# A change to a kernel

A Trainium2 kernel in Tile. Each change is traced through the code before it is run; then its result is given, and at the end why.

## The inputs

From the reference program:

~~~python
D_MODEL = 2048
BATCH = 1
SEQ = 256
DEPTH = 1
N_MIXERS = 3
N_MEM = 256
NORM_EPS = 1e-6
SSD_EXPAND = 2
SSD_INNER = SSD_EXPAND * D_MODEL
SSD_HEADDIM = 64
SSD_HEADS = SSD_INNER // SSD_HEADDIM
SSD_STATE = 128
SSD_GROUPS = 8
SSD_CONV = 4
SSD_CHUNK = 128
SSD_CONV_DIM = SSD_INNER + 2 * SSD_GROUPS * SSD_STATE
SSD_IN_DIM = SSD_INNER + SSD_CONV_DIM + 2 * SSD_HEADS
DT_MIN = 1e-3
DT_MAX = 1e-1
MLSTM_HEADS = 8
MLSTM_QK_DIM = D_MODEL // 2
MLSTM_V_DIM = D_MODEL
MLSTM_QK_HEAD = MLSTM_QK_DIM // MLSTM_HEADS
MLSTM_V_HEAD = MLSTM_V_DIM // MLSTM_HEADS
MLSTM_CHUNK = 128
MLSTM_IN_DIM = 2 * MLSTM_QK_DIM + 2 * MLSTM_V_DIM + 4 * MLSTM_HEADS
RG_WIDTH = D_MODEL
RG_BLOCKS = 8
RG_BLOCK_DIM = RG_WIDTH // RG_BLOCKS
RG_CONV = 4
RG_C = 8.0
RG_A_MIN = 0.9
RG_A_MAX = 0.999
XA_HEADS = 4
XA_HEAD_DIM = D_MODEL // XA_HEADS
FFN_DIM = 5632
FFN_CONV = 3
kernel_name = "bidir_hybrid_ssd_mlstm_rglru_trunk"
~~~

The reference program's inputs, by name, type and shape:

~~~text
x: float32 [1, 256, 2048]
mem: float32 [1, 256, 2048]
mem_norm: float32 [2048]
mix_norm: float32 [1, 2048]
xattn_norm: float32 [1, 2048]
xattn_wq: float32 [1, 2048, 2048]
xattn_wkv: float32 [1, 2048, 4096]
xattn_wo: float32 [1, 2048, 2048]
ffn_norm: float32 [1, 2048]
ffn_w_up: float32 [1, 2048, 11264]
ffn_conv_w: float32 [1, 3, 5632]
ffn_conv_b: float32 [1, 5632]
ffn_w_down: float32 [1, 5632, 2048]
ssd_w_in: float32 [1, 2048, 10368]
ssd_conv_w: float32 [1, 4, 6144]
ssd_conv_b: float32 [1, 6144]
ssd_dt_bias: float32 [1, 2, 64]
ssd_a_log: float32 [1, 2, 64]
ssd_d_skip: float32 [1, 64]
ssd_norm: float32 [1, 4096]
ssd_w_out: float32 [1, 4096, 2048]
mlstm_w_in: float32 [0, 2048, 6176]
mlstm_gate_bias: float32 [0, 4, 8]
mlstm_head_norm: float32 [0, 2048]
mlstm_w_out: float32 [0, 2048, 2048]
rglru_w_in: float32 [0, 2048, 4096]
rglru_conv_w: float32 [0, 4, 2048]
rglru_conv_b: float32 [0, 2048]
rglru_gate_w: float32 [0, 2, 8, 256, 512]
rglru_gate_b: float32 [0, 2, 8, 512]
rglru_lambda: float32 [0, 2, 2048]
rglru_w_out: float32 [0, 2048, 2048]
final_norm: float32 [2048]
~~~

## The kernel

This version passes the check below.

~~~python
from contextlib import ExitStack
import concourse.bass as bass
import concourse.tile as tile
from concourse import mybir
from concourse.masks import make_identity
from concourse._compat import with_exitstack
F32 = mybir.dt.float32
F32R = mybir.dt.float32r
AF = mybir.ActivationFunctionType
ALU = mybir.AluOpType
AX = mybir.AxisListType
P = 128
T = 256
D = 2048
INNER = 4096
GROUPS = 8
FFN = 5632
EPS = 1e-6
HEAD_SCALE = 512.0 ** -0.5
PARAM_WIDTHS = [
    ("g_mix", 16), ("g_xa", 16), ("g_ffn", 16), ("g_mem", 16), ("g_ssd", 32), ("dskip", 32),
    ("conv_w", 192), ("conv_b", 48), ("fconv_w", 132), ("fconv_b", 44), ("dt_bias", 1), ("a_log", 1),
]
PARAM_AT = {}
_at = 0
for _n, _w in PARAM_WIDTHS:
    PARAM_AT[_n] = _at
    _at += _w
NPARAM = _at
@with_exitstack
def kernel_body(
    ctx: ExitStack,
    tc: tile.TileContext,
    x: bass.AP,
    mem: bass.AP,
    params: bass.AP,
    final_norm: bass.AP,
    w_in: bass.AP,
    w_out: bass.AP,
    wq: bass.AP,
    wkv: bass.AP,
    wo: bass.AP,
    w_up: bass.AP,
    w_down: bass.AP,
    out: bass.AP,
):
    nc = tc.nc
    const = ctx.enter_context(tc.tile_pool(name="const", bufs=1))
    dram = ctx.enter_context(tc.tile_pool(name="dram", bufs=1, space=bass.MemoryType.DRAM))
    ring_raw = ctx.enter_context(tc.tile_pool(name="ring_raw", bufs=5))
    ring = ctx.enter_context(tc.tile_pool(name="ring", bufs=4))
    unit_pool = ctx.enter_context(tc.tile_pool(name="unit_pool", bufs=11))
    ps_g = ctx.enter_context(tc.tile_pool(name="ps_g", bufs=2, space=bass.MemoryType.PSUM))
    ps_m = ctx.enter_context(tc.tile_pool(name="ps_m", bufs=4, space=bass.MemoryType.PSUM))
    def sb(pool, shape, tag, dtype=F32, **kw):
        return pool.tile(shape, dtype, tag=tag, name=tag, **kw)
    def psum_g():
        return sb(ps_g, [P, 2, 512], "psg")
    def psum_m():
        return sb(ps_m, [P, 512], "psm")
    par = sb(const, [P, NPARAM], "par")
    nc.gpsimd.dma_start(out=par, in_=params)
    def pcol(name, i=0):
        c = PARAM_AT[name] + i
        return par[:, c:c + 1]
    ident = sb(const, [P, P], "ident")
    make_identity(nc, ident)
    ones = sb(const, [P, P], "ones")
    nc.gpsimd.memset(ones, 1.0)
    tri = sb(const, [P, 2, P], "tri")
    nc.gpsimd.memset(tri, 1.0)
    nc.gpsimd.affine_select(out=tri[:, 0, :], in_=tri[:, 0, :], compare_op=ALU.is_ge, fill=0.0,
                            base=0, pattern=[[1, P]], channel_multiplier=-1)
    nc.gpsimd.affine_select(out=tri[:, 1, :], in_=tri[:, 1, :], compare_op=ALU.is_ge, fill=0.0,
                            base=0, pattern=[[-1, P]], channel_multiplier=1)
    def new_unit():
        both = sb(unit_pool, [P, 4, 2, T], "unit", F32R)
        return both[:, :, 0, :], both[:, :, 1, :], both
    def split_scaled(unit, j, src, gcol):
        hi, lo, _ = unit
        nc.scalar.activation(out=hi[:, j, :], in_=src, func=AF.Identity, scale=gcol)
        nc.vector.scalar_tensor_tensor(out=lo[:, j, :], in0=src, scalar=gcol,
                                       in1=hi[:, j, :].bitcast(F32), op0=ALU.mult, op1=ALU.subtract)
    def split_plain(hi, lo, src):
        nc.scalar.copy(out=hi, in_=src)
        nc.vector.tensor_tensor(out=lo, in0=src, in1=hi.bitcast(F32), op=ALU.subtract)
    def load_raw(wv, k0, cols):
        width = sum(n for _, n in cols)
        kc = 1024 // width
        raw = sb(ring_raw, [P, kc, width], "raw")
        at = 0
        for c0, n in cols:
            nc.sync.dma_start(out=raw[:, :, at:at + n], in_=wv[:, k0:k0 + kc, c0:c0 + n])
            at += n
        return raw
    def load_weights(wv, k0, cols, raw=None):
        width = sum(n for _, n in cols)
        kc = 1024 // width
        if raw is None:
            raw = load_raw(wv, k0, cols)
        hi = sb(ring, [P, kc, width], "w_hi", F32R)
        lo = sb(ring, [P, kc, width], "w_lo", F32R)
        split_plain(hi, lo, raw)
        return hi, lo
    def kview(w):
        return w.rearrange("(kt p) n -> p kt n", p=P)
    def gemm_feat(units, wv, cols, k_first=0, first_raw=None):
        width = sum(n for _, n in cols)
        nft = width // P
        kc = 1024 // width
        nk = 4 * len(units)
        ps = psum_g()
        banks = [ps[:, b, :] for b in range((nft + 1) // 2)]
        for k0 in range(0, nk, kc):
            hi, lo = load_weights(wv, k_first + k0, cols, first_raw if k0 == 0 else None)
            for kk in range(kc):
                kt = k0 + kk
                uh = units[kt // 4][0][:, kt % 4, :]
                ul = units[kt // 4][1][:, kt % 4, :]
                for ft in range(nft):
                    dst = banks[ft // 2][:, (ft % 2) * T:(ft % 2 + 1) * T]
                    wh = hi[:, kk, ft * P:(ft + 1) * P]
                    wl = lo[:, kk, ft * P:(ft + 1) * P]
                    first = kt == 0 and ft % 2 == 0
                    last = kt == nk - 1 and (ft % 2 == 1 or ft == nft - 1)
                    nc.tensor.matmul(dst, wh, uh, start=first, stop=False, skip_group_check=True)
                    nc.tensor.matmul(dst, wh, ul, start=False, stop=False, skip_group_check=True)
                    nc.tensor.matmul(dst, wl, uh, start=False, stop=last, skip_group_check=True)
        return banks
    def gemm_feat_wide(units, wv, c0, dst):
        nk = 4 * len(units)
        ps = psum_g()
        for k0 in range(0, nk, 4):
            hi, lo = load_weights(wv, k0, [(c0, 2 * P)])
            for kk in range(4):
                kt = k0 + kk
                unit = units[kt // 4]
                for ft in range(2):
                    fs = slice(ft * P, (ft + 1) * P)
                    nc.tensor.matmul(ps[:, ft, :], hi[:, kk, fs], unit[2][:, kt % 4].rearrange("p s t -> p (s t)"),
                                     start=(kt == 0), stop=False, skip_group_check=True)
                    nc.tensor.matmul(ps[:, ft, :T], lo[:, kk, fs], unit[0][:, kt % 4, :], start=False,
                                     stop=(kt == nk - 1), skip_group_check=True)
        nc.scalar.copy(out=dst, in_=ps[:, :, T:])
        nc.vector.tensor_tensor(out=dst, in0=ps[:, :, :T], in1=dst, op=ALU.add)
    def gemm_tok(units, wv, c0, k_first=0):
        nk = 4 * len(units)
        banks = [psum_m() for _ in range(2)]
        for k0 in range(0, nk, 2):
            hi, lo = load_weights(wv, k_first + k0, [(c0, 512)])
            order = [(0, 0), (0, 1), (1, 0), (1, 1)]
            if k0 == nk - 2:
                order = [(0, 0), (1, 0), (0, 1), (1, 1)]
            for kk, tt in order:
                kt = k0 + kk
                uh = units[kt // 4][0][:, kt % 4, tt * P:(tt + 1) * P]
                ul = units[kt // 4][1][:, kt % 4, tt * P:(tt + 1) * P]
                nc.tensor.matmul(banks[tt], uh, hi[:, kk, :], start=(kt == 0), stop=False)
                nc.tensor.matmul(banks[tt], uh, lo[:, kk, :], start=False, stop=False)
                nc.tensor.matmul(banks[tt], ul, hi[:, kk, :], start=False, stop=(kt == nk - 1))
        return banks
    def two(bank):
        return bank.rearrange("p (j t) -> p j t", t=T)
    def rows2(r):
        return r.unsqueeze(1).broadcast_to([P, 2, T])
    def add_square(pool, acc, src2, first):
        if first:
            nc.scalar.activation(out=acc, in_=src2, func=AF.Square)
        else:
            sq = sb(pool, [P, 2, T], "sq")
            nc.scalar.activation(out=sq, in_=src2, func=AF.Square)
            nc.vector.tensor_tensor(out=acc, in0=acc, in1=sq, op=ALU.add)
    def rsqrt_mean(pool, dst, total, n, tags=("rs_v", "rs_s")):
        shape = [dst.shape[0], dst.shape[1]]
        v = sb(pool, shape, tags[0])
        s = sb(pool, shape, tags[1])
        nc.vector.tensor_scalar(out=v, in0=total, scalar1=1.0 / n, scalar2=EPS, op0=ALU.mult, op1=ALU.add)
        nc.scalar.activation(out=s, in_=v, func=AF.Sqrt)
        nc.vector.reciprocal(out=dst, in_=s)
        nc.vector.tensor_tensor(out=v, in0=v, in1=dst, op=ALU.mult)
        nc.vector.tensor_tensor(out=v, in0=v, in1=s, op=ALU.add)
        nc.vector.tensor_scalar(out=v, in0=v, scalar1=0.5, scalar2=None, op0=ALU.mult)
        nc.vector.reciprocal(out=dst, in_=v)
    def inv_rms(pool, acc, dst, n, tags=("rs_v", "rs_s")):
        ps = psum_m()
        nc.tensor.matmul(ps[:, :T], ones, acc[:, 0, :], start=True, stop=False)
        nc.tensor.matmul(ps[:, :T], ones, acc[:, 1, :], start=False, stop=True)
        rsqrt_mean(pool, dst, ps[:, :T], n, tags)
    r_mix = sb(const, [P, T], "r_mix")
    r_ssd = sb(const, [P, T], "r_ssd")
    xT_d = sb(dram, [P, 16, T], "xT_d")
    cum_d = sb(dram, [2, P, P], "cum_d")
    ecum_d = sb(dram, [P, P], "ecum_d")
    w_in_v = kview(w_in)
    units_mix = [new_unit() for _ in range(4)]
    with tc.tile_pool(name="xin", bufs=1) as xin:
        xt = [sb(xin, [P, D], f"x{tt}") for tt in range(2)]
        dt_w = []
        for q4 in range(4):
            if q4 == 2:
                dt_w.append(load_raw(w_in_v, 0, [(10240, P)]))
            for tt in range(2):
                nc.sync.dma_start(out=xt[tt][:, q4 * 512:(q4 + 1) * 512],
                                    in_=x[tt * P:(tt + 1) * P, q4 * 512:(q4 + 1) * 512])
        ss = sb(xin, [P, 2, 4], "x_ss")
        for u in range(4):
            stage = sb(xin, [P, 4, T], "x_stage", bufs=2)
            for jj in range(2):
                ps = psum_m()
                for j in range(2):
                    kt = u * 4 + jj * 2 + j
                    for tt in range(2):
                        nc.tensor.transpose(out=ps[:, j * T + tt * P:j * T + (tt + 1) * P],
                                            in_=xt[tt][:, kt * P:(kt + 1) * P], identity=ident)
                for j in range(2):
                    split_scaled(units_mix[u], jj * 2 + j, two(ps)[:, j, :], pcol("g_mix", u * 4 + jj * 2 + j))
                nc.vector.tensor_copy(out=stage[:, jj * 2:jj * 2 + 2, :], in_=two(ps))
            nc.sync.dma_start(out=xT_d[:, u * 4:(u + 1) * 4, :], in_=stage)
        dt_bank = gemm_feat(units_mix, w_in_v, [(10240, P)], first_raw=dt_w[0])[0]
        for q4 in range(4):
            for tt in range(2):
                junk = sb(xin, [P, 512], "x_junk")
                nc.scalar.activation(out=junk, in_=xt[tt][:, q4 * 512:(q4 + 1) * 512], func=AF.Square,
                                     accum_out=ss[:, tt, q4:q4 + 1])
        tot = sb(xin, [P, 2], "x_tot")
        r_x = sb(xin, [P, 2], "r_x")
        nc.vector.tensor_reduce(out=tot, in_=ss, axis=AX.X, op=ALU.add)
        rsqrt_mean(xin, r_x, tot, D)
        ps = psum_m()
        for tt in range(2):
            rb = sb(xin, [P, P], "r_b", bufs=2)
            nc.vector.tensor_scalar(out=rb, in0=ones, scalar1=r_x[:, tt:tt + 1], scalar2=None, op0=ALU.mult)
            nc.tensor.matmul(ps[:, tt * P:(tt + 1) * P], rb, ident, start=(tt == 0), stop=(tt == 1), skip_group_check=True)
        nc.vector.tensor_copy(out=r_mix, in_=ps[:, :T])
    dt_tok = sb(const, [P, 2, P], "dt_tok")
    ncum_tok = sb(const, [P, 2, P], "ncum_tok")
    dx_tok = sb(const, [P, 2, 64], "dx_tok")
    units_y = []
    with tc.tile_pool(name="ssd", bufs=1) as ssd:
        acc_y = sb(ssd, [P, 2, T], "acc_y")
        room = [sb(ssd, [P, 8, T], "r"), sb(ssd, [P, 4, T], "t2", bufs=2)]
        pieces = [room[0][:, i, :] for i in range(8)] + [room[1][:, i, :] for i in range(4)]
        xr = pieces[0]
        nc.vector.tensor_tensor(out=xr, in0=dt_bank[:, :T], in1=r_mix, op=ALU.mult)
        nc.vector.tensor_scalar(out=xr, in0=xr, scalar1=pcol("dt_bias"), scalar2=None, op0=ALU.add)
        ex = pieces[1]
        nc.scalar.activation(out=ex, in_=xr, func=AF.Abs)
        nc.scalar.activation(out=ex, in_=ex, func=AF.Exp, scale=-1.0)
        w1 = pieces[2]
        nc.vector.tensor_scalar(out=w1, in0=ex, scalar1=1.0, scalar2=None, op0=ALU.add)
        lw = pieces[3]
        nc.scalar.activation(out=lw, in_=w1, func=AF.Ln)
        nc.vector.tensor_scalar(out=w1, in0=w1, scalar1=-1.0, scalar2=None, op0=ALU.add)
        eq = pieces[4]
        nc.vector.tensor_scalar(out=eq, in0=w1, scalar1=0.0, scalar2=None, op0=ALU.is_equal)
        nc.vector.tensor_tensor(out=w1, in0=w1, in1=eq, op=ALU.add)
        nc.vector.reciprocal(out=w1, in_=w1)
        nc.vector.tensor_tensor(out=lw, in0=lw, in1=w1, op=ALU.mult)
        nc.vector.tensor_tensor(out=lw, in0=lw, in1=eq, op=ALU.add)
        nc.vector.tensor_tensor(out=lw, in0=lw, in1=ex, op=ALU.mult)
        dtT = pieces[5]
        nc.vector.scalar_tensor_tensor(out=dtT, in0=xr, scalar=0.0, in1=lw, op0=ALU.max, op1=ALU.add)
        a_neg = sb(const, [P, 1], "a_neg")
        nc.scalar.activation(out=a_neg, in_=pcol("a_log"), func=AF.Exp)
        nc.vector.tensor_scalar(out=a_neg, in0=a_neg, scalar1=-1.0, scalar2=None, op0=ALU.mult)
        laT = pieces[6]
        nc.vector.tensor_scalar(out=laT, in0=dtT, scalar1=a_neg, scalar2=None, op0=ALU.mult)
        la_tok = pieces[7].rearrange("p (c l) -> p c l", l=P)
        for src, dst in ((dtT, dt_tok), (laT, la_tok)):
            ps = psum_m()
            for c in range(2):
                nc.tensor.transpose(out=ps[:, c * P:(c + 1) * P], in_=src[:, c * P:(c + 1) * P], identity=ident)
            nc.vector.tensor_copy(out=dst.rearrange("p c h -> p (c h)"), in_=ps[:, :T])
        cumT = pieces[8].rearrange("p (c l) -> p c l", l=P)
        for c in range(2):
            ps = psum_m()
            nc.tensor.matmul(ps[:, :T], la_tok[:, c, :], tri.rearrange("p d l -> p (d l)"), start=True, stop=True)
            nc.vector.tensor_copy(out=cumT[0:64, c, :], in_=ps[0:64, 0:P])
            nc.vector.tensor_copy(out=cumT[64:128, c, :], in_=ps[64:128, P:2 * P])
            nc.sync.dma_start(out=cum_d[c], in_=cumT[:, c, :])
        dec = pieces[9][:, :P]
        for c, end in ((0, P - 1), (1, 0)):
            rows = slice(c * 64, (c + 1) * 64)
            nc.vector.tensor_scalar(out=dec[rows], in0=cumT[rows, c, :], scalar1=cumT[rows, c, end:end + 1],
                                    scalar2=None, op0=ALU.subtract)
            nc.scalar.activation(out=dec[rows], in_=dec[rows], func=AF.Exp, scale=-1.0)
            nc.vector.tensor_tensor(out=dec[rows], in0=dec[rows], in1=dtT[rows, c * P:(c + 1) * P], op=ALU.mult)
        ps = psum_m()
        for c in range(2):
            nc.tensor.transpose(out=ps[:, c * P:(c + 1) * P], in_=cumT[:, c, :], identity=ident)
        nc.vector.tensor_scalar(out=ncum_tok.rearrange("p c h -> p (c h)"), in0=ps[:, :T], scalar1=-1.0,
                                scalar2=None, op0=ALU.mult)
        ecum = pieces[10][:, :P]
        for c in range(2):
            rows = slice((1 - c) * 64, (2 - c) * 64)
            nc.scalar.activation(out=ecum[rows], in_=cumT[rows, c, :], func=AF.Exp)
        nc.sync.dma_start(out=ecum_d, in_=ecum)
        ps = psum_m()
        nc.tensor.transpose(out=ps[:, :P], in_=dec, identity=ident)
        nc.vector.tensor_copy(out=dx_tok.rearrange("p c h -> p (c h)"), in_=ps[:, :P])
        def conv_silu(banks, f0s, dst):
            for b, bank in enumerate(banks):
                s = sb(ssd, [P, 2, T], "cv_s", bufs=2)
                nc.vector.tensor_tensor(out=s, in0=two(bank), in1=rows2(r_mix), op=ALU.mult)
                a = dst[:, 2 * b:2 * b + 2, :]
                for j in range(2):
                    f = f0s[2 * b + j]
                    w = lambda t: pcol("conv_w", f * 4 + t)
                    nc.scalar.activation(out=a[:, j, :], in_=s[:, j, :], func=AF.Identity, scale=w(2), bias=pcol("conv_b", f))
                    for tap, off in ((0, 2), (1, 1)):
                        nc.vector.scalar_tensor_tensor(out=a[:, j, off:], in0=s[:, j, :T - off], scalar=w(tap),
                                                       in1=a[:, j, off:], op0=ALU.mult, op1=ALU.add)
                    nc.vector.scalar_tensor_tensor(out=a[:, j, :T - 1], in0=s[:, j, 1:], scalar=w(3),
                                                   in1=a[:, j, :T - 1], op0=ALU.mult, op1=ALU.add)
                nc.scalar.activation(out=a, in_=a, func=AF.Silu)
        def project(g):
            xs = sb(ssd, [P, 4, T], "xs", bufs=2)
            conv_silu(gemm_feat(units_mix, w_in_v, [(INNER + g * 512, 512)]), [g * 4 + j for j in range(4)], xs)
            bc = sb(ssd, [P, 2, T], "bc", bufs=2)
            conv_silu(gemm_feat(units_mix, w_in_v, [(2 * INNER + g * P, P), (2 * INNER + 1024 + g * P, P)]),
                      [32 + g, 40 + g], bc)
            return xs, bc
        def project_z(g):
            sz = sb(ssd, [P, 4, T], "sz")
            for b, bank in enumerate(gemm_feat(units_mix, w_in_v, [(g * 512, 512)])):
                nc.vector.tensor_tensor(out=sz[:, 2 * b:2 * b + 2, :], in0=two(bank), in1=rows2(r_mix), op=ALU.mult)
                nc.scalar.activation(out=sz[:, 2 * b:2 * b + 2, :], in_=sz[:, 2 * b:2 * b + 2, :], func=AF.Silu)
            return sz
        ecum_v = ecum_d.rearrange("(d g j q) l -> g q d j l", d=2, g=GROUPS, q=2)
        cum_v = cum_d.rearrange("c (d g h) l -> c g d h l", d=2, g=GROUPS)
        def scan_group(g, xs, bc, sz):
            hs = slice(g * 8, (g + 1) * 8)
            er = sb(ssd, [P, 2, 4, P], "er")
            for q in range(2):
                for d in range(2):
                    nc.sync.dma_start(out=er[q * 64:(q + 1) * 64, d], in_=ecum_v[g, q, d].partition_broadcast(64))
            xs_tok = sb(ssd, [P, 2, 512], "xs_tok")
            xsd = sb(ssd, [P, 2, 512], "xsd")
            for c in range(2):
                ps = psum_m()
                for j in range(4):
                    nc.tensor.transpose(out=ps[:, j * P:(j + 1) * P], in_=xs[:, j, c * P:(c + 1) * P], identity=ident)
                nc.scalar.copy(out=xs_tok[:, c, :], in_=ps)
                nc.vector.tensor_tensor(out=xsd[:, c, :].rearrange("p (h f) -> p h f", f=64),
                                        in0=ps.rearrange("p (h f) -> p h f", f=64),
                                        in1=dx_tok[:, c, hs].unsqueeze(2).broadcast_to([P, 8, 64]), op=ALU.mult)
            b_tok = sb(ssd, [P, 2, P], "b_tok")
            ps = psum_m()
            for c in range(2):
                nc.tensor.transpose(out=ps[:, c * P:(c + 1) * P], in_=bc[:, 0, c * P:(c + 1) * P], identity=ident)
            nc.scalar.copy(out=b_tok.rearrange("p c n -> p (c n)"), in_=ps[:, :T])
            st = sb(ssd, [P, 2, 512], "st")
            for c in range(2):
                ps = psum_m()
                nc.tensor.matmul(ps, b_tok[:, c, :], xsd[:, c, :], start=True, stop=True)
                nc.scalar.copy(out=st[:, c, :], in_=ps)
            for c in range(2):
                cl = slice(c * P, (c + 1) * P)
                r = sb(ssd, [P, 2, 8, P], "r")
                nc.sync.dma_start(out=r, in_=cum_v[c, g].partition_broadcast(P))
                ps_cb = psum_m()
                nc.tensor.matmul(ps_cb[:, :P], bc[:, 0, cl], bc[:, 1, cl], start=True, stop=True)
                cb = sb(ssd, [P, 2, P], "cb")
                nc.vector.tensor_tensor(out=cb, in0=ps_cb[:, :P].unsqueeze(1).broadcast_to([P, 2, P]), in1=tri, op=ALU.mult)
                t1 = r[:, 0]
                t2 = sb(ssd, [P, 8, P], "t2", bufs=2)
                for h in range(8):
                    hf, hb = g * 8 + h, 64 + g * 8 + h
                    nc.scalar.activation(out=t1[:, h, :], in_=t1[:, h, :], func=AF.Identity, bias=ncum_tok[:, c, hf:hf + 1])
                    nc.vector.scalar_tensor_tensor(out=t1[:, h, :], in0=r[:, 1, h, :], scalar=ncum_tok[:, c, hb:hb + 1],
                                                   in1=t1[:, h, :], op0=ALU.add, op1=ALU.min)
                nc.scalar.activation(out=t1, in_=t1, func=AF.Exp)
                for h in range(8):
                    hf, hb = g * 8 + h, 64 + g * 8 + h
                    nc.scalar.activation(out=t2[:, h, :], in_=cb[:, 1, :], func=AF.Copy, scale=dt_tok[:, c, hb:hb + 1])
                    nc.vector.scalar_tensor_tensor(out=t2[:, h, :], in0=cb[:, 0, :], scalar=dt_tok[:, c, hf:hf + 1],
                                                   in1=t2[:, h, :], op0=ALU.mult, op1=ALU.add)
                nc.vector.tensor_tensor(out=t2, in0=t2, in1=t1, op=ALU.mult)
                ps_o = psum_m()
                for j in range(4):
                    nc.tensor.matmul(ps_o[:, j * P:(j + 1) * P], st[:, 1 - c, j * P:(j + 1) * P], bc[:, 1, cl],
                                     start=(j == 0), stop=(j == 3), skip_group_check=True)
                ps_y = psum_m()
                for h in range(8):
                    dst = ps_y[(h % 2) * 64:(h % 2 + 1) * 64, (h // 2) * P:(h // 2 + 1) * P]
                    nc.tensor.matmul(dst, xs_tok[:, c, h * 64:(h + 1) * 64], t2[:, h, :],
                                     start=(h < 2), stop=(h >= 6), skip_group_check=True)
                for j in range(4):
                    nc.vector.scalar_tensor_tensor(out=xs[:, j, cl], in0=xs[:, j, cl], scalar=pcol("dskip", g * 4 + j),
                                                   in1=ps_y[:, j * P:(j + 1) * P], op0=ALU.mult, op1=ALU.add)
                yo = er[:, 1 - c]
                nc.vector.tensor_tensor(out=yo, in0=ps_o.rearrange("p (j l) -> p j l", l=P), in1=yo, op=ALU.mult)
                nc.vector.tensor_tensor(out=xs[:, :, cl], in0=xs[:, :, cl], in1=yo, op=ALU.add)
            unit = new_unit()
            for b in range(2):
                bs = slice(2 * b, 2 * b + 2)
                nc.vector.tensor_tensor(out=xs[:, bs, :], in0=xs[:, bs, :], in1=sz[:, bs, :], op=ALU.mult)
                add_square(ssd, acc_y, xs[:, bs, :], g == 0 and b == 0)
                for j in range(2 * b, 2 * b + 2):
                    split_scaled(unit, j, xs[:, j, :], pcol("g_ssd", g * 4 + j))
            units_y.append(unit)
        nxt = project(0)
        for g in range(GROUPS):
            cur = nxt
            if g + 1 < GROUPS:
                nxt = project(g + 1)
            sz = project_z(g)
            scan_group(g, *cur, sz)
        inv_rms(ssd, acc_y, r_ssd, INNER, ("cb", "b_tok"))
    def residual_units(pool, hT, banks, u, gname, acc_t, r=None):
        unit = new_unit()
        for b, bank in enumerate(banks):
            hv = hT[:, u * 4 + 2 * b:u * 4 + 2 * b + 2, :]
            if r is None:
                nc.vector.tensor_tensor(out=hv, in0=two(bank), in1=hv, op=ALU.add)
            else:
                t = sb(pool, [P, 2, T], "res_t", bufs=2)
                nc.vector.tensor_tensor(out=t, in0=two(bank), in1=rows2(r), op=ALU.mult)
                nc.vector.tensor_tensor(out=hv, in0=t, in1=hv, op=ALU.add)
            add_square(pool, acc_t, hv, u == 0 and b == 0)
            for j in range(2 * b, 2 * b + 2):
                split_scaled(unit, j, hT[:, u * 4 + j, :], pcol(gname, u * 4 + j))
        return unit
    units_mem = [new_unit() for _ in range(4)]
    with tc.tile_pool(name="memp", bufs=1) as memp:
        mt = []
        for tt in range(2):
            m = sb(memp, [P, D], f"mem{tt}")
            nc.sync.dma_start(out=m, in_=mem[tt * P:(tt + 1) * P, :])
            ss = sb(memp, [P, 4], f"mss{tt}")
            for q4 in range(4):
                junk = sb(memp, [P, 512], "junk")
                nc.scalar.activation(out=junk, in_=m[:, q4 * 512:(q4 + 1) * 512], func=AF.Square,
                                     accum_out=ss[:, q4:q4 + 1])
            rs = sb(memp, [P, 1], f"mrs{tt}")
            tot = sb(memp, [P, 1], f"mtot{tt}")
            nc.vector.tensor_reduce(out=tot, in_=ss, axis=AX.X, op=ALU.add)
            rsqrt_mean(memp, rs, tot, D)
            nc.vector.tensor_scalar(out=m, in0=m, scalar1=rs, scalar2=None, op0=ALU.mult)
            mt.append(m)
        for u in range(4):
            for jj in range(2):
                ps = psum_m()
                for j in range(2):
                    kt = u * 4 + jj * 2 + j
                    for tt in range(2):
                        nc.tensor.transpose(out=ps[:, j * T + tt * P:j * T + (tt + 1) * P],
                                            in_=mt[tt][:, kt * P:(kt + 1) * P], identity=ident)
                for j in range(2):
                    split_scaled(units_mem[u], jj * 2 + j, two(ps)[:, j, :], pcol("g_mem", u * 4 + jj * 2 + j))
    with tc.tile_pool(name="res", bufs=1) as res:
        hT = sb(res, [P, 16, T], "hT")
        r_xa = sb(res, [P, T], "r_xa")
        r_ffn = sb(res, [P, T], "r_ffn")
        nc.sync.dma_start(out=hT, in_=xT_d)
        with tc.tile_pool(name="att", bufs=1) as att:
            w_out_v = kview(w_out)
            units_xa = []
            acc_h = sb(att, [P, 2, T], "acc_h")
            for u in range(4):
                banks = gemm_feat(units_y, w_out_v, [(u * 512, 512)])
                units_xa.append(residual_units(att, hT, banks, u, "g_xa", acc_h, r_ssd))
            inv_rms(att, acc_h, r_xa, D)
            wkv_v = kview(wkv)
            wq_v = kview(wq)
            units_o = []
            r_col = sb(att, [P, 2], "r_col")
            ps = psum_m()
            for tt in range(2):
                nc.tensor.transpose(out=ps[:, tt * P:(tt + 1) * P], in_=r_xa[:, tt * P:(tt + 1) * P], identity=ident)
            nc.vector.tensor_scalar(out=r_col.unsqueeze(2), in0=ps[:, :T].rearrange("p (c l) -> p c l", l=P)[:, :, 0:1],
                                    scalar1=HEAD_SCALE, scalar2=None, op0=ALU.mult)
            def pair(tag, shape):
                return (sb(att, shape, tag + "_hi", F32R), sb(att, shape, tag + "_lo", F32R))
            def split_banks(dst, banks):
                for b, bank in enumerate(banks):
                    split_plain(dst[0][:, 2 * b:2 * b + 2, :], dst[1][:, 2 * b:2 * b + 2, :], two(bank))
                return dst
            def query(hd):
                return split_banks(pair("q", [P, 4, T]), gemm_feat(units_xa, wq_v, [(hd * 512, 512)]))
            def key(hd):
                return split_banks(pair("k", [P, 4, T]), gemm_feat(units_mem, wkv_v, [(hd * 512, 512)]))
            def value(hd):
                v = pair("v", [P, 2, 512])
                for tt, bank in enumerate(gemm_tok(units_mem, wkv_v, D + hd * 512)):
                    split_plain(v[0][:, tt, :], v[1][:, tt, :], bank)
                return v
            def three(out_ap, lhsT, rhs, first, last):
                nc.tensor.matmul(out_ap, lhsT[0], rhs[0], start=first, stop=False, skip_group_check=True)
                nc.tensor.matmul(out_ap, lhsT[0], rhs[1], start=False, stop=False, skip_group_check=True)
                nc.tensor.matmul(out_ap, lhsT[1], rhs[0], start=False, stop=last, skip_group_check=True)
            def weights_of(hd, q, k):
                ps = psum_m()
                for tt in range(2):
                    for j in range(4):
                        three(two(ps)[:, tt, :], [a[:, j, tt * P:(tt + 1) * P] for a in q], [a[:, j, :] for a in k],
                              tt == 0 and j == 0, tt == 1 and j == 3)
                mx = sb(att, [P, 2], "mx")
                nc.vector.tensor_reduce(out=mx, in_=two(ps), axis=AX.X, op=ALU.max)
                nc.vector.scalar_tensor_tensor(out=mx, in0=mx, scalar=-1.0, in1=r_col, op0=ALU.mult, op1=ALU.mult)
                p_t = sb(att, [P, 2, T], "p_t")
                sm = sb(att, [P, 2], "sm")
                for tt in range(2):
                    nc.scalar.activation(out=p_t[:, tt, :], in_=two(ps)[:, tt, :], func=AF.Exp, scale=r_col[:, tt:tt + 1],
                                         bias=mx[:, tt:tt + 1], accum_out=sm[:, tt:tt + 1])
                nc.vector.reciprocal(out=sm, in_=sm)
                for tt in range(2):
                    nc.vector.tensor_scalar(out=p_t[:, tt, :], in0=p_t[:, tt, :], scalar1=sm[:, tt:tt + 1],
                                            scalar2=None, op0=ALU.mult)
                return p_t
            def attend(hd, p_t, v):
                ps = psum_m()
                for mm in range(2):
                    for tt in range(2):
                        nc.tensor.transpose(out=ps[:, mm * T + tt * P:mm * T + (tt + 1) * P],
                                            in_=p_t[:, tt, mm * P:(mm + 1) * P], identity=ident)
                pT = pair("pT", [P, 2, T])
                split_plain(pT[0], pT[1], two(ps))
                banks = []
                for b in range(2):
                    ps = psum_m()
                    for j in range(2):
                        c0 = (2 * b + j) * P
                        for mm in range(2):
                            three(two(ps)[:, j, :], [a[:, mm, c0:c0 + P] for a in v], [a[:, mm, :] for a in pT],
                                  j == 0 and mm == 0, j == 1 and mm == 1)
                    banks.append(ps)
                units_o.append(split_banks(new_unit(), banks))
            q, k, v = query(0), key(0), value(0)
            for hd in range(4):
                p_t = weights_of(hd, q, k)
                if hd < 3:
                    q = query(hd + 1)
                attend(hd, p_t, v)
                if hd < 3:
                    k, v = key(hd + 1), value(hd + 1)
            wo_v = kview(wo)
            units_ffn = []
            acc_f = sb(att, [P, 2, T], "acc_h")
            for u in range(4):
                banks = gemm_feat(units_o, wo_v, [(u * 512, 512)])
                units_ffn.append(residual_units(att, hT, banks, u, "g_ffn", acc_f))
            inv_rms(att, acc_f, r_ffn, D)
        with tc.tile_pool(name="ffn", bufs=1) as ffn:
            h_tok = sb(ffn, [P, 2, D], "h_tok")
            fn_bc = sb(ffn, [P, D], "fn_bc")
            nc.sync.dma_start(out=fn_bc, in_=final_norm.partition_broadcast(P))
            w_up_v = kview(w_up)
            w_down_v = kview(w_down)
            def ffn_unit(i):
                sg = sb(ffn, [P, 4, T], "sg")
                for b in range(2):
                    s = sb(ffn, [P, 2, T], "f_s", bufs=2)
                    gemm_feat_wide(units_ffn, w_up_v, i * 512 + b * 256, s)
                    nc.vector.tensor_tensor(out=s, in0=s, in1=rows2(r_ffn), op=ALU.mult)
                    a = sb(ffn, [P, 2, T], "f_a")
                    for j in range(2):
                        f = i * 4 + 2 * b + j
                        w = lambda t: pcol("fconv_w", f * 3 + t)
                        nc.scalar.activation(out=a[:, j, :], in_=s[:, j, :], func=AF.Identity, scale=w(1),
                                             bias=pcol("fconv_b", f))
                        nc.vector.scalar_tensor_tensor(out=a[:, j, 1:], in0=s[:, j, :T - 1], scalar=w(0),
                                                       in1=a[:, j, 1:], op0=ALU.mult, op1=ALU.add)
                        nc.vector.scalar_tensor_tensor(out=a[:, j, :T - 1], in0=s[:, j, 1:], scalar=w(2),
                                                       in1=a[:, j, :T - 1], op0=ALU.mult, op1=ALU.add)
                    nc.scalar.activation(out=sg[:, 2 * b:2 * b + 2, :], in_=a, func=AF.Silu)
                unit = new_unit()
                for b in range(2):
                    bs = slice(2 * b, 2 * b + 2)
                    s = sb(ffn, [P, 2, T], "f_s", bufs=2)
                    gemm_feat_wide(units_ffn, w_up_v, FFN + i * 512 + b * 256, s)
                    nc.vector.tensor_tensor(out=s, in0=s, in1=rows2(r_ffn), op=ALU.mult)
                    nc.vector.tensor_tensor(out=s, in0=s, in1=sg[:, bs, :], op=ALU.mult)
                    split_plain(unit[0][:, bs, :], unit[1][:, bs, :], s)
                return unit
            def to_tokens():
                for tt in range(2):
                    for q4 in range(4):
                        ps = psum_m()
                        for j in range(4):
                            nc.tensor.transpose(out=ps[:, j * P:(j + 1) * P],
                                                in_=hT[:, q4 * 4 + j, tt * P:(tt + 1) * P], identity=ident)
                        nc.scalar.copy(out=h_tok[:, tt, q4 * 512:(q4 + 1) * 512], in_=ps)
            units_h = []
            for i in range(6):
                units_h.append(ffn_unit(i))
                if i == 0:
                    to_tokens()
            for n in range(4):
                for tt, bank in enumerate(gemm_tok(units_h, w_down_v, n * 512)):
                    hv = h_tok[:, tt, n * 512:(n + 1) * 512]
                    nc.vector.tensor_tensor(out=hv, in0=bank, in1=hv, op=ALU.add)
            units_h = [ffn_unit(i) for i in range(6, 11)]
            fss = sb(ffn, [P, 2, 4], "fss")
            warm = sb(ffn, [P, 1], "warm")
            nc.vector.tensor_tensor(out=warm, in0=units_h[-1][1][:, 3, 0:1].bitcast(F32),
                                    in1=units_h[-1][1][:, 3, 0:1].bitcast(F32), op=ALU.mult)
            nc.scalar.activation(out=warm, in_=warm, func=AF.Sqrt)
            for n in range(4):
                ns = slice(n * 512, (n + 1) * 512)
                for tt, bank in enumerate(gemm_tok(units_h, w_down_v, n * 512, k_first=24)):
                    hv = h_tok[:, tt, ns]
                    nc.vector.tensor_tensor(out=hv, in0=bank, in1=hv, op=ALU.add)
                    junk = sb(ffn, [P, 512], "f_junk")
                    nc.scalar.activation(out=junk, in_=hv, func=AF.Square, accum_out=fss[:, tt, n:n + 1])
                    if n < 3:
                        nc.vector.tensor_tensor(out=hv, in0=hv, in1=fn_bc[:, ns], op=ALU.mult)
            for tt in range(2):
                frs = sb(ffn, [P, 1], f"frs{tt}")
                ftot = sb(ffn, [P, 1], f"ftot{tt}")
                nc.vector.tensor_reduce(out=ftot, in_=fss[:, tt, :], axis=AX.X, op=ALU.add)
                rsqrt_mean(ffn, frs, ftot, D, (f"rs_v{tt}", f"rs_s{tt}"))
                for n in range(4):
                    ns = slice(n * 512, (n + 1) * 512)
                    hv = h_tok[:, tt, ns]
                    if n == 3:
                        nc.vector.scalar_tensor_tensor(out=hv, in0=hv, scalar=frs, in1=fn_bc[:, ns],
                                                       op0=ALU.mult, op1=ALU.mult)
                    elif n == 1:
                        nc.scalar.activation(out=hv, in_=hv, func=AF.Copy, scale=frs)
                    else:
                        nc.vector.tensor_scalar(out=hv, in0=hv, scalar1=frs, scalar2=None, op0=ALU.mult)
                    nc.sync.dma_start(out=out[tt * P:(tt + 1) * P, ns], in_=hv)
def kernel(**inputs):
    import numpy as _np
    import concourse.bacc as _bacc
    import concourse.tile as _tile
    from concourse import mybir as _mybir
    from concourse.bass_utils import run_bass_kernel_spmd as _run
    def cols(a):
        return _np.asarray(a).reshape(-1, P).T
    def taps(a):
        a = _np.asarray(a)
        return a.reshape(a.shape[0], -1, P).transpose(2, 1, 0).reshape(P, -1)
    dskip = _np.broadcast_to(_np.asarray(inputs["ssd_d_skip"][0]).reshape(64, 1), (64, 64))
    params = _np.ascontiguousarray(_np.concatenate([
        cols(inputs["mix_norm"][0]), cols(inputs["xattn_norm"][0]), cols(inputs["ffn_norm"][0]),
        cols(inputs["mem_norm"]), cols(inputs["ssd_norm"][0]), cols(dskip),
        taps(inputs["ssd_conv_w"][0]), cols(inputs["ssd_conv_b"][0]),
        taps(inputs["ffn_conv_w"][0]), cols(inputs["ffn_conv_b"][0]),
        cols(inputs["ssd_dt_bias"][0]), cols(inputs["ssd_a_log"][0])], axis=1))
    feeds = [
        ("x", inputs["x"][0]), ("mem", inputs["mem"][0]), ("params", params),
        ("final_norm", inputs["final_norm"]), ("w_in", inputs["ssd_w_in"][0]), ("w_out", inputs["ssd_w_out"][0]),
        ("wq", inputs["xattn_wq"][0]), ("wkv", inputs["xattn_wkv"][0]), ("wo", inputs["xattn_wo"][0]),
        ("w_up", inputs["ffn_w_up"][0]), ("w_down", inputs["ffn_w_down"][0]),
    ]
    nc = _bacc.Bacc("TRN2", target_bir_lowering=False, num_devices=1)
    arrays, args = {}, []
    for name, a in feeds:
        a = _np.ascontiguousarray(a)
        arrays[f"in_{name}_dram"] = a
        args.append(nc.dram_tensor(f"in_{name}_dram", a.shape, _mybir.dt.from_np(a.dtype), kind="ExternalInput").ap())
    args.append(nc.dram_tensor("out_0_dram", (T, D), _mybir.dt.float32, kind="ExternalOutput").ap())
    with _tile.TileContext(nc, schedule_with_timeline_sim=True) as tc:
        kernel_body(tc, *args)
    r = _run(nc, [arrays], core_ids=[0])
    return r.results[0]["out_0_dram"].reshape(1, T, D)
~~~

## The check

Each version is built for the chip and then run in the instruction-level simulator with its race detector on. The run must end, and the outputs must be finite and agree with the reference within bounds. A version can fail by a data race, a semaphore race, a deadlock, NaN or inf, wrong values, a read of memory that it has not written, or a refusal by the build. The simulator fills memory that was never written with NaN and refuses most reads of bytes that still belong to an earlier tile. Tile gives a tile its slot at its first write; tiles of one tag take their slots in the order in which the code first writes them, while other ready work may be reordered; a deadlock over slots is found when the kernel is built.

## Change 1, to the kernel above

~~~diff
--- before.py
+++ after.py
@@ -181,14 +181,24 @@
         nc.vector.tensor_tensor(out=v, in0=v, in1=s, op=ALU.add)
         nc.vector.tensor_scalar(out=v, in0=v, scalar1=0.5, scalar2=None, op0=ALU.mult)
         nc.vector.reciprocal(out=dst, in_=v)
-    def inv_rms(pool, acc, dst, n, tags=("rs_v", "rs_s")):
+    def inv_rms_cols(pool, acc, dst, n):
         ps = psum_m()
-        nc.tensor.matmul(ps[:, :T], ones, acc[:, 0, :], start=True, stop=False)
-        nc.tensor.matmul(ps[:, :T], ones, acc[:, 1, :], start=False, stop=True)
-        rsqrt_mean(pool, dst, ps[:, :T], n, tags)
+        for tt in range(2):
+            for j in range(2):
+                nc.tensor.matmul(ps[:, 2 * tt:2 * tt + 2], acc[:, j, tt * P:(tt + 1) * P], ones[:, 0:2],
+                                 start=(tt == 0 and j == 0), stop=(tt == 1 and j == 1), skip_group_check=True)
+        tot = sb(pool, [P, 2, 1], "rc_tot")
+        nc.vector.tensor_copy(out=tot, in_=ps[:, :4].rearrange("p (c l) -> p c l", l=2)[:, :, 0:1])
+        rsqrt_mean(pool, dst, tot.rearrange("p c l -> p (c l)"), n, ("rc_v", "rc_s"))
+    def spread_rows(pool, dst, col):
+        ps = psum_m()
+        for tt in range(2):
+            rb = sb(pool, [P, P], "r_b", bufs=2)
+            nc.vector.tensor_scalar(out=rb, in0=ones, scalar1=col[:, tt:tt + 1], scalar2=None, op0=ALU.mult)
+            nc.tensor.matmul(ps[:, tt * P:(tt + 1) * P], rb, ident, start=(tt == 0), stop=(tt == 1), skip_group_check=True)
+        nc.vector.tensor_copy(out=dst, in_=ps[:, :T])
     r_mix = sb(const, [P, T], "r_mix")
-    r_ssd = sb(const, [P, T], "r_ssd")
-    xT_d = sb(dram, [P, 16, T], "xT_d")
+    r_ssd = sb(const, [P, 2], "r_ssd")
     cum_d = sb(dram, [2, P, P], "cum_d")
     ecum_d = sb(dram, [P, P], "ecum_d")
     w_in_v = kview(w_in)
@@ -204,7 +214,6 @@
                                     in_=x[tt * P:(tt + 1) * P, q4 * 512:(q4 + 1) * 512])
         ss = sb(xin, [P, 2, 4], "x_ss")
         for u in range(4):
-            stage = sb(xin, [P, 4, T], "x_stage", bufs=2)
             for jj in range(2):
                 ps = psum_m()
                 for j in range(2):
@@ -214,8 +223,6 @@
                                             in_=xt[tt][:, kt * P:(kt + 1) * P], identity=ident)
                 for j in range(2):
                     split_scaled(units_mix[u], jj * 2 + j, two(ps)[:, j, :], pcol("g_mix", u * 4 + jj * 2 + j))
-                nc.vector.tensor_copy(out=stage[:, jj * 2:jj * 2 + 2, :], in_=two(ps))
-            nc.sync.dma_start(out=xT_d[:, u * 4:(u + 1) * 4, :], in_=stage)
         dt_bank = gemm_feat(units_mix, w_in_v, [(10240, P)], first_raw=dt_w[0])[0]
         for q4 in range(4):
             for tt in range(2):
@@ -226,12 +233,7 @@
         r_x = sb(xin, [P, 2], "r_x")
         nc.vector.tensor_reduce(out=tot, in_=ss, axis=AX.X, op=ALU.add)
         rsqrt_mean(xin, r_x, tot, D)
-        ps = psum_m()
-        for tt in range(2):
-            rb = sb(xin, [P, P], "r_b", bufs=2)
-            nc.vector.tensor_scalar(out=rb, in0=ones, scalar1=r_x[:, tt:tt + 1], scalar2=None, op0=ALU.mult)
-            nc.tensor.matmul(ps[:, tt * P:(tt + 1) * P], rb, ident, start=(tt == 0), stop=(tt == 1), skip_group_check=True)
-        nc.vector.tensor_copy(out=r_mix, in_=ps[:, :T])
+        spread_rows(xin, r_mix, r_x)
     dt_tok = sb(const, [P, 2, P], "dt_tok")
     ncum_tok = sb(const, [P, 2, P], "ncum_tok")
     dx_tok = sb(const, [P, 2, 64], "dx_tok")
@@ -406,22 +408,38 @@
                 nxt = project(g + 1)
             sz = project_z(g)
             scan_group(g, *cur, sz)
-        inv_rms(ssd, acc_y, r_ssd, INNER, ("cb", "b_tok"))
-    def residual_units(pool, hT, banks, u, gname, acc_t, r=None):
+        inv_rms_cols(ssd, acc_y, r_ssd, INNER)
+    def transposed_unit(u, src, gname):
         unit = new_unit()
-        for b, bank in enumerate(banks):
-            hv = hT[:, u * 4 + 2 * b:u * 4 + 2 * b + 2, :]
-            if r is None:
-                nc.vector.tensor_tensor(out=hv, in0=two(bank), in1=hv, op=ALU.add)
-            else:
-                t = sb(pool, [P, 2, T], "res_t", bufs=2)
-                nc.vector.tensor_tensor(out=t, in0=two(bank), in1=rows2(r), op=ALU.mult)
-                nc.vector.tensor_tensor(out=hv, in0=t, in1=hv, op=ALU.add)
-            add_square(pool, acc_t, hv, u == 0 and b == 0)
-            for j in range(2 * b, 2 * b + 2):
-                split_scaled(unit, j, hT[:, u * 4 + j, :], pcol(gname, u * 4 + j))
+        for jj in range(2):
+            ps = psum_m()
+            for j in range(2):
+                kt = u * 4 + jj * 2 + j
+                for tt in range(2):
+                    nc.tensor.transpose(out=ps[:, j * T + tt * P:j * T + (tt + 1) * P],
+                                        in_=src(tt, kt), identity=ident)
+            for j in range(2):
+                split_scaled(unit, jj * 2 + j, two(ps)[:, j, :], pcol(gname, u * 4 + jj * 2 + j))
         return unit
-    units_mem = [new_unit() for _ in range(4)]
+    def residual_units(pool, h_tok, units, wv, gname, ss, r=None):
+        out_units = []
+        for u in range(4):
+            for tt, bank in enumerate(gemm_tok(units, wv, u * 512)):
+                hv = h_tok[:, tt, u * 512:(u + 1) * 512]
+                if r is None:
+                    nc.vector.tensor_tensor(out=hv, in0=bank, in1=hv, op=ALU.add)
+                else:
+                    nc.vector.scalar_tensor_tensor(out=hv, in0=bank, scalar=r[:, tt:tt + 1], in1=hv,
+                                                   op0=ALU.mult, op1=ALU.add)
+                junk = sb(pool, [P, 512], "h_junk", bufs=2)
+                nc.scalar.activation(out=junk, in_=hv, func=AF.Square, accum_out=ss[:, tt, u:u + 1])
+            out_units.append(transposed_unit(u, lambda tt, kt: h_tok[:, tt, kt * P:(kt + 1) * P], gname))
+        return out_units
+    def rms_cols(pool, ss, dst, tag):
+        tot = sb(pool, [P, 2], tag)
+        nc.vector.tensor_reduce(out=tot, in_=ss, axis=AX.X, op=ALU.add)
+        rsqrt_mean(pool, dst, tot, D)
+    units_mem = []
     with tc.tile_pool(name="memp", bufs=1) as memp:
         mt = []
         for tt in range(2):
@@ -439,37 +457,21 @@
             nc.vector.tensor_scalar(out=m, in0=m, scalar1=rs, scalar2=None, op0=ALU.mult)
             mt.append(m)
         for u in range(4):
-            for jj in range(2):
-                ps = psum_m()
-                for j in range(2):
-                    kt = u * 4 + jj * 2 + j
-                    for tt in range(2):
-                        nc.tensor.transpose(out=ps[:, j * T + tt * P:j * T + (tt + 1) * P],
-                                            in_=mt[tt][:, kt * P:(kt + 1) * P], identity=ident)
-                for j in range(2):
-                    split_scaled(units_mem[u], jj * 2 + j, two(ps)[:, j, :], pcol("g_mem", u * 4 + jj * 2 + j))
+            units_mem.append(transposed_unit(u, lambda tt, kt: mt[tt][:, kt * P:(kt + 1) * P], "g_mem"))
     with tc.tile_pool(name="res", bufs=1) as res:
-        hT = sb(res, [P, 16, T], "hT")
-        r_xa = sb(res, [P, T], "r_xa")
+        h_tok = sb(res, [P, 2, D], "h_tok")
         r_ffn = sb(res, [P, T], "r_ffn")
-        nc.sync.dma_start(out=hT, in_=xT_d)
+        for tt in range(2):
+            nc.sync.dma_start(out=h_tok[:, tt, :], in_=x[tt * P:(tt + 1) * P, :])
         with tc.tile_pool(name="att", bufs=1) as att:
-            w_out_v = kview(w_out)
-            units_xa = []
-            acc_h = sb(att, [P, 2, T], "acc_h")
-            for u in range(4):
-                banks = gemm_feat(units_y, w_out_v, [(u * 512, 512)])
-                units_xa.append(residual_units(att, hT, banks, u, "g_xa", acc_h, r_ssd))
-            inv_rms(att, acc_h, r_xa, D)
+            h_ss = sb(att, [P, 2, 4], "h_ss")
+            units_xa = residual_units(att, h_tok, units_y, kview(w_out), "g_xa", h_ss, r_ssd)
+            r_col = sb(att, [P, 2], "r_col")
+            rms_cols(att, h_ss, r_col, "h_tot")
+            nc.vector.tensor_scalar(out=r_col, in0=r_col, scalar1=HEAD_SCALE, scalar2=None, op0=ALU.mult)
             wkv_v = kview(wkv)
             wq_v = kview(wq)
             units_o = []
-            r_col = sb(att, [P, 2], "r_col")
-            ps = psum_m()
-            for tt in range(2):
-                nc.tensor.transpose(out=ps[:, tt * P:(tt + 1) * P], in_=r_xa[:, tt * P:(tt + 1) * P], identity=ident)
-            nc.vector.tensor_scalar(out=r_col.unsqueeze(2), in0=ps[:, :T].rearrange("p (c l) -> p c l", l=P)[:, :, 0:1],
-                                    scalar1=HEAD_SCALE, scalar2=None, op0=ALU.mult)
             def pair(tag, shape):
                 return (sb(att, shape, tag + "_hi", F32R), sb(att, shape, tag + "_lo", F32R))
             def split_banks(dst, banks):
@@ -534,15 +536,12 @@
                 attend(hd, p_t, v)
                 if hd < 3:
                     k, v = key(hd + 1), value(hd + 1)
-            wo_v = kview(wo)
-            units_ffn = []
-            acc_f = sb(att, [P, 2, T], "acc_h")
-            for u in range(4):
-                banks = gemm_feat(units_o, wo_v, [(u * 512, 512)])
-                units_ffn.append(residual_units(att, hT, banks, u, "g_ffn", acc_f))
-            inv_rms(att, acc_f, r_ffn, D)
+            f_ss = sb(att, [P, 2, 4], "f_ss")
+            units_ffn = residual_units(att, h_tok, units_o, kview(wo), "g_ffn", f_ss)
+            r_f = sb(att, [P, 2], "r_f")
+            rms_cols(att, f_ss, r_f, "f_tot")
+            spread_rows(att, r_ffn, r_f)
         with tc.tile_pool(name="ffn", bufs=1) as ffn:
-            h_tok = sb(ffn, [P, 2, D], "h_tok")
             fn_bc = sb(ffn, [P, D], "fn_bc")
             nc.sync.dma_start(out=fn_bc, in_=final_norm.partition_broadcast(P))
             w_up_v = kview(w_up)
@@ -573,19 +572,9 @@
                     nc.vector.tensor_tensor(out=s, in0=s, in1=sg[:, bs, :], op=ALU.mult)
                     split_plain(unit[0][:, bs, :], unit[1][:, bs, :], s)
                 return unit
-            def to_tokens():
-                for tt in range(2):
-                    for q4 in range(4):
-                        ps = psum_m()
-                        for j in range(4):
-                            nc.tensor.transpose(out=ps[:, j * P:(j + 1) * P],
-                                                in_=hT[:, q4 * 4 + j, tt * P:(tt + 1) * P], identity=ident)
-                        nc.scalar.copy(out=h_tok[:, tt, q4 * 512:(q4 + 1) * 512], in_=ps)
             units_h = []
             for i in range(6):
                 units_h.append(ffn_unit(i))
-                if i == 0:
-                    to_tokens()
             for n in range(4):
                 for tt, bank in enumerate(gemm_tok(units_h, w_down_v, n * 512)):
                     hv = h_tok[:, tt, n * 512:(n + 1) * 512]
~~~

### Trace

1. Hunks in order.
 - `inv_rms` becomes `inv_rms_cols` (one `psm` bank, tags `rc_tot`, `rc_v`, `rc_s`) and `spread_rows` (one `psm` bank, tag `r_b`). `r_ssd` shrinks to [P,2] and `xT_d` goes.
 - The `x_stage` tile, its copies and its DMA go.
 - The r_mix broadcast moves into `spread_rows(xin, r_mix, r_x)`.
 - `inv_rms_cols(ssd, acc_y, r_ssd, INNER)` replaces the old call.
 - `transposed_unit` is new: one `unit` slot and two `psm` banks.
 - `residual_units` now uses `gemm_tok` (two `psm` banks) in place of `gemm_feat` (`psg`), followed by `transposed_unit`.
 - `rms_cols` is new. `units_mem` is built through `transposed_unit`.
 - `hT` becomes `h_tok` in `res`, loaded from `x`. The attention scale comes from `h_ss`.
 - The `wo` projection goes the same way, then `spread_rows(att, r_ffn, r_f)`.
 - The `h_tok` in `ffn` and `to_tokens` go.

2. `inv_rms_cols`. The matmul has stationary `acc[:, j, tt*P:(tt+1)*P]` (128 by 128) and moving `ones[:, 0:2]`, so the output is 128 tokens by 2 columns. Trips (tt,j): (0,0) start, columns 0:2; (0,1) adds; (1,0) has start False, columns 2:4; (1,1) stop. Does (1,0) add to stale data? The Trainium skill's PSUM page says `first_mm` clears the bits of the whole bank over the written quadrants, so columns 2:4 have clear bits and are overwritten. The j = 1 addend then accumulates. Columns 0 and 2 are taken through `[:, :, 0:1]` into `tot` [P,2,1]. `rsqrt_mean` gets [P,2] operands, and `dst` `r_ssd` is [P,2]. Closed.

3. `spread_rows`: `rb` holds col[p] along its row; `rb.T @ ident` gives out[m,n] = col[n] on all m. That is the removed block with a pool argument. `r_ffn` is [P,T] and is written by the final copy before `ffn_unit` reads it. Closed.

4. SSD space, since it is near the limit. Tags in `ssd`: acc_y 2, r 8, t2 8, cv_s 4, xs 8, bc 4, sz 4, er 4, xs_tok 4, xsd 4, b_tok 1, st 4, cb 1, sq 2 = 58 KiB = 59392 bytes. Rings 20 + 32 KiB and units 11 × 8 = 88 KiB give 143360. `const` was about 8844 and loses 1016. The three new [P,2] tags add at most about 100 bytes after padding. The sum is about 210700, below about 208 KiB. It is also smaller than before the change. Closed.

5. `residual_units` values. `gemm_tok(units, wv, u * 512)` gives banks tt of [128 tokens, 512]. `hv` is `h_tok[:, tt, u*512:(u+1)*512]`; with r it is bank·r[token] + hv, with a [P,1] scalar, one PSUM input and one SBUF input. `accum_out=ss[:, tt, u:u+1]` fills all 8 entries over u = 0..3 before `tensor_reduce` over X. `h_tok` is written by `nc.sync.dma_start(out=h_tok[:, tt, :], in_=x[...])` first. Closed for values.

6. Unit slots. `unit_pool` has `bufs=11`. First writes in code order: mix 0..3, y 0..7, mem 0..3, xa 0..3. The mix units are last read in `project_z(7)`; y7 is written at the end of `scan_group(7)`, after that. So once the mix units are free, 8 y units leave 3 slots. mem0, mem1 and mem2 take them. mem3 is the twelfth live unit: when does it get a slot? Only when a y unit is released. Every `gemm_tok(units_y, ...)` loops `k0` over nk = 32, so each y unit is read for u = 0, 1, 2 and 3. The earliest release is y0 after its reads in the u = 3 projection. Hence mem3 cannot be written before the u = 3 projection starts.

7. Can the u = 3 projection start without mem3? Before the change the projection used `psum_g`, whose banks were evacuated into `hT`, with no unit slot needed, so it could. Now it uses `psum_m`, tag `psm`, with 4 bufs. The order of first writes for `psm`:
 - mem3 jj=0 and mem3 jj=1: transposes into `ps`. The only readers are the `split_scaled` calls into mem3, so both banks stay held until mem3 has a slot.
 - gemm u=0: two banks, read by the add into `hv`, then free. At this point 2 + 2 = 4 banks, which fits.
 - xa0 jj=0 and jj=1: they take the two banks that u=0 freed. Their readers are the splits into xa0, a `unit` tile first written after mem3.
 - gemm u=1: needs two banks. Held now: 2 for mem3 and 2 for xa0, that is 4 of 4.

8. Is there an escape? Could xa0 take a slot ahead of mem3? The slots are all occupied (8 y + mem0..2 = 11), and tiles of one tag are first written in code order, so no. Could gemm u=1 overtake the transposes of xa0 or of mem3 for a bank? The `psm` tiles also follow code order: the code of `residual_units` calls `transposed_unit(u, ...)` before the next `gemm_tok`. Could mem0..2 be freed early? Their readers are `key(0)` and `value(0)`, whose projections run later and `value` itself needs `psm`; `key`'s and `value`'s later reads for hd = 1..3 come after that too. Could the split release a bank without the slot? `split_scaled` writes `hi[:, j, :]` of the waiting unit while reading `two(ps)[:, j, :]`, so no.

9. The cycle: mem3 waits for a y slot; y waits for gemm u=3; gemm u=1, before it, waits for a `psm` bank; the banks wait for the splits into mem3 and xa0; xa0 waits behind mem3. It does not depend on timing or engine choice.

10. The remaining places. The `wo` stage: the units then live are xa and mem, whose last readers precede it, and the four units_o, so the four ffn units find slots among 11. `rms_cols` is used with tags `h_tot` and `f_tot`; `r_col` is scaled in place by `HEAD_SCALE`, which matches the former product. The lambdas in `transposed_unit` are called at once, so `mt` and `h_tok` are resolved properly. The down projection adds into `h_tok` [P,2,D], now already holding the residual. No second fault there.

11. Weighing. Numerics, operands and space hold. The one fault is the slot cycle across `unit` and `psm`, present on every schedule and met while the kernel is built. The forecast is a deadlock reported by the build.

Verdict before the run: it deadlocks (chance of passing: 4 in 100).

### Result

The version deadlocked.

~~~text
DeadlockException: Deadlock detected!
Tile unit_7016 (needed by I-7022, InstActivation from kernel.py::81) is waiting for a slot of tag 'unit' (without tag= or offset=, a tile's tag is its name) of pool 'unit_pool' (bufs=11); all of that tag's slots are held by unit_1544, unit_2361, unit_3180, unit_3999, unit_4818, unit_5637, unit_6456, unit_6874, unit_6959, unit_6978, unit_6997.
Tile psm_7362 (needed by I-7370, InstMatmult from kernel.py::158) is waiting for a slot of tag 'psm' (without tag= or offset=, a tile's tag is its name) of pool 'ps_m' (bufs=4); all of that tag's slots are held by psm_7017, psm_7026, psm_7344, psm_7353.
Tile w_hi_7438 (needed by I-7440, InstTensorCopy from kernel.py::85) is waiting for a slot of tag 'w_hi' (without tag= or offset=, a tile's tag is its name) of pool 'ring' (bufs=4); all of that tag's slots are held by w_hi_7366, w_hi_7384, w_hi_7402, w_hi_7420.
Tile raw_7526 (needed by I-7527, InstDMACopy from kernel.py::93) is waiting for a slot of tag 'raw' (without tag= or offset=, a tile's tag is its name) of pool 'ring_raw' (bufs=5); all of that tag's slots are held by raw_7436, raw_7454, raw_7472, raw_7490, raw_7508.
If the tiles on a line above must be live at the same time, raise bufs= for their tag or give some of them another tag.
  line 644, in kernel: with _tile.TileContext(nc, schedule_with_timeline_sim=True) as tc:
~~~

## Trying a fix

Step 9 found this cycle: `unit_7016` is the mem3 of step 6, `psm_7017` and `psm_7026` are its banks, `psm_7344` and `psm_7353` those of xa0, and `psm_7362` is the bank that the u = 1 projection lacks. All four projections must precede the xa transposes.

~~~diff
--- before.py
+++ after.py
@@ -434,4 +434,5 @@
                 junk = sb(pool, [P, 512], "h_junk", bufs=2)
                 nc.scalar.activation(out=junk, in_=hv, func=AF.Square, accum_out=ss[:, tt, u:u + 1])
+        for u in range(4):
             out_units.append(transposed_unit(u, lambda tt, kt: h_tok[:, tt, kt * P:(kt + 1) * P], gname))
         return out_units
~~~

While mem3 waits it holds two of four `psm` banks; each projection needs the other two, which its adds into `h_tok` free. The u = 3 projection then releases the y units, and 4 mem plus 4 xa units fit 11 slots. No tile is added and `h_tok` keeps every block until its transposes. The remaining risk is an error in the new column reductions that the deadlock hid. Chance of passing: 88 in 100.

The patched version passed the check.

The pass confirms that the cycle is gone and that the values and space agree with the check; the patched version was not run on a chip. The patch cures the fault. It gives up interleaving each unit's transposes with the next projection, also at the `wo` stage, where slots were free. "All four projections must precede the xa transposes" is too strong: building `units_mem` after the `w_out` projection is another place to mend.

## Why change 1 failed

The deciding rule is Tile's stated one: tiles of one tag are first written in code order, so neither a later unit nor a later bank can go ahead of a waiting one.

In the passing kernel the projection used `psum_g`, and its banks drained into `hT` without needing a unit slot. The splits for the xa units read `hT` and held no bank, so the same twelfth unit merely waited.

On a chip. The build stops while the instructions are being ordered, so no program exists and nothing reaches a chip.

The trace in hindsight. The forecast was right. Steps 6 to 9 decided it, and they hold: the message lists exactly their count, 11 of 11 and 4 of 4. The space figures of step 4 recount the same: `const` 8844 bytes before the change and before padding, `ssd` 58 KiB, rings and units 143360. The result settles the doubts of step 8, that xa0 or the u=1 bank might overtake. The failing version stopped at the build, so the values in steps 2, 3, 5 and 10 were first run in the patched version, which passed.

To carry over. When a projection moves to a PSUM tag shared with transposes whose only readers write units still waiting for a slot, count both tags together in code order. Check whether the projection that would release the unit slots can still get its banks.
